# A change to a kernel

A Trainium2 kernel in raw Bass. Each change is traced through the code before it is run; then its result is given, and at the end why.

## The inputs

From the reference program:

~~~python
D_MODEL = 1024
BATCH = 1
SEQ = 4096
DEPTH = 1
CHUNK = 64
HEAD_DIM = 64
A_Q_HEADS = 8
A_KV_HEADS = 2
A_GROUP = A_Q_HEADS // A_KV_HEADS
A_WINDOW = 128
A_BACK_CHUNKS = A_WINDOW // CHUNK - 1
A_WIDTH = A_Q_HEADS * HEAD_DIM
A_KV_WIDTH = A_KV_HEADS * HEAD_DIM
B_HEADS = 8
B_BACK_CHUNKS = 8
B_MAX_REL = 128
B_WIDTH = B_HEADS * HEAD_DIM
N_BRANCHES = 2
ROT_DIM = HEAD_DIM // 4
ROPE_THETA = 500000.0
EPS = 1e-5
NEG_INF = -1e30
IN_SPLITS = [A_WIDTH, A_KV_WIDTH, A_KV_WIDTH, A_WIDTH,
             B_WIDTH, B_WIDTH, B_WIDTH, B_WIDTH,
             D_MODEL, D_MODEL]
IN_TOTAL = int(sum(IN_SPLITS))
kernel_name = "hybrid_swa_sink_chunked_relpos_block"
_drawn_inputs = setup_inputs
def setup_inputs(seed: int = 0) -> dict:
    key = jax.random.key(seed)
    ks = jax.random.split(key, 12)
    f32 = jnp.float32
    x = jax.random.normal(ks[0], (BATCH, SEQ, D_MODEL), f32)
    norm_g = 1.0 + 0.02 * jax.random.normal(ks[1], (DEPTH, D_MODEL), f32)
    w_in = jax.random.normal(ks[2], (DEPTH, D_MODEL, IN_TOTAL), f32) * D_MODEL ** -0.5
    a_sinks = 0.5 * jax.random.normal(ks[3], (DEPTH, A_Q_HEADS), f32)
    b_rel_bias = 0.1 * jax.random.normal(ks[4], (DEPTH, B_HEADS, 2 * B_MAX_REL + 1), f32)
    w_br_a = jax.random.normal(ks[5], (DEPTH, A_WIDTH, D_MODEL), f32) * A_WIDTH ** -0.5
    w_br_b = jax.random.normal(ks[6], (DEPTH, B_WIDTH, D_MODEL), f32) * B_WIDTH ** -0.5
    gate_bias = 0.02 * jax.random.normal(ks[7], (DEPTH, N_BRANCHES, D_MODEL), f32)
    w_out = jax.random.normal(ks[8], (DEPTH, D_MODEL, D_MODEL), f32) * D_MODEL ** -0.5
    final_g = 1.0 + 0.02 * jax.random.normal(ks[9], (D_MODEL,), f32)
    return {"x": x, "norm_g": norm_g, "w_in": w_in, "a_sinks": a_sinks,
            "b_rel_bias": b_rel_bias, "w_br_a": w_br_a, "w_br_b": w_br_b,
            "gate_bias": gate_bias, "w_out": w_out, "final_g": final_g}
def setup_inputs(seed=0):
    import zlib
    import numpy as np
    out = dict(_drawn_inputs(seed))
    spreads = {}
    factors = {'norm_g': 8.0, 'a_sinks': 8.0, 'b_rel_bias': 8.0, 'gate_bias': 8.0, 'final_g': 2.85}
    for name, (base, spread) in spreads.items():
        noise = np.random.default_rng([zlib.crc32(name.encode()), seed]).standard_normal(out[name].shape)
        drawn = base * np.exp(spread * noise) if base else spread * noise
        out[name] = __import__('jax').numpy.asarray(drawn.astype(out[name].dtype))
    for name, factor in factors.items():
        out[name] = (out[name] * factor).astype(out[name].dtype)
    return out
~~~

## The kernel

This version passes the check below. Parts that the changes do not touch are left out, as marked.

~~~python
import concourse.bass as bass
from concourse import mybir
import numpy as np
FP32 = mybir.dt.float32
FP32R = mybir.dt.float32r
BF16 = mybir.dt.bfloat16
ALU = mybir.AluOpType
ACT = mybir.ActivationFunctionType
AX = mybir.AxisListType
P = 128
D = 1024
KT = D // P
SEQ = 4096
BLK = 512
TT = BLK // P
NBLK = SEQ // BLK
HD = 64
HALF_ROT = HD // 8
PAIRS = 4
SETS = 2 * PAIRS
CHUNK = 64
A_KEYS = 2 * P
B_KEYS = 5 * P
B_HALF = B_KEYS // 2
BACK = B_KEYS // P - 1
NEG = -1e30
EPS = 1e-5
SCALE = HD ** -0.5
ORDER = [0, 4, 1, 5, 2, 6, 3, 7]
POS = {s: n for n, s in enumerate(ORDER)}
A_TURNS = [[(0, 0), (1, 0)], [(0, 1), (1, 1)], [(0, 2), (1, 2)], [(0, 3), (1, 3), (0, -1), (1, -1)]]
B_TURNS = [[(0, -1)], [(1, -1)], [(0, 0)], [(1, 0)], [(0, -2)], [(1, -2)], [(0, 1)], [(1, 1)],
           [(0, -3), (1, -3)], [(0, 2), (1, 2)], [(0, -4), (1, -4), (0, 3), (1, 3)]]
A_BURSTS = [[0], [1], [2], [3, -1]]
B_BURSTS = [[-1], [0], [-2], [1], [-3], [2], [-4, 3]]
A_OUT = (0, 1, 1, 0)
B_OUT = (0, 1, 0, 1, 0, 0, 1, 0, 0, 1, 0)
RING = 4
def turns_of(s):
    return A_TURNS if s < PAIRS else B_TURNS
def bursts_of(s):
    return A_BURSTS if s < PAIRS else B_BURSTS
def queries_of(s, j):
    back = 1 if s < PAIRS else BACK
    t0, t1 = max(j, 0), min(TT - 1, j + back)
    return t0, t1 - t0 + 1
def segments(s, u, first):
    out, col = [], 0
    for hh, j in turns_of(s)[u]:
        if first and j < 0:
            continue
        t0, n = queries_of(s, j)
        out.append((hh, j, t0, n, col))
        col += n * P
    assert col <= BLK
    return out
def weight_tiles():
    names = "k0 q0 v0 k4 q4 z0 q1 z4 k5 q5 z1 q2 z5 k6 q6 z2 q3 z6 k7 q7 z3 z7"
    tiles = [("vt", kk) for kk in range(O_TILES)] + [(t[0], int(t[1])) for t in names.split()]
    for d in range(AHEAD):
        tiles += [("ga", d), ("gb", d)]
    for d in range(KT):
        tiles.append(("br", d))
        if d + AHEAD < KT:
            tiles += [("ga", d + AHEAD), ("gb", d + AHEAD)]
    return tiles + [("o", e) for e in range(KT)]
AHEAD = 3
HALVES = 2
O_TILES = KT // HALVES
V_BANK = 1
SQUARED_AT = (4, 5, 8, 10)
SPREAD_AT = 12
BROADCAST_AT = 17
NORMED_AT = 18
TILES = weight_tiles()
NW = len(TILES)
assert NW % 2 == 0 and len(set(TILES)) == NW
O_BANKED = 2
A_BEATS = "T0 F G T1 V0 F H D T2 V1 S0 F E0 T3 V2 F S1 V3 F E1 F F S2 F E2 F F S3 F E3 F"
B_BEATS = "F T0 F G T1 F H D T2 V0 F T3 F T4 V1 S0 F T5 E0 F T6 V2 S1 F T7 E1 F T8 V3 S2 F T9 E2 V4 S3 T10 F E3 V5 F V6"
BEATS_QUARTERS = 12
NORM_AFTER = 4
EARLY = 1
ROW_PARTS = 4
SPLIT_AT = (3, 1)
KEPT = range(PAIRS - 1, SETS)
QUARTERS = 4
def block_plan():
    plan = []
    def tile(name, n):
        i = TILES.index((name, n))
        return [[("mm", i, c)] for c in range(QUARTERS - 1)] + [[("mm", i, QUARTERS - 1), ("job", name, n)]]
    def tiles(first, last):
        return [g for t in TILES[TILES.index(first):TILES.index(last) + 1] for g in tile(*t)]
    q, v, k4 = tile("q", 0), tile("v", 0), tile("k", 4)
    lead = [[("mm", n, c)] for n in range(O_TILES) for c in range(QUARTERS)]
    lead[0] = [("claim_v",), *lead[0]]
    lead[-1] = [*lead[-1], ("v_out",)]
    lead += [*tile("k", 0), q[0], [*q[1], ("rope_in_k", 0)], q[2], [("rope_k", 0), *q[3]],
             v[0], [*v[1], ("rope_in", 0)], v[2], [("rope", 0), *v[3]], [("turn_v", 0), *k4[0]], *k4[1:], *tile("q", 4)]
    for t in range(TT):
        at_ = QUARTERS * O_TILES + 15 + t
        lead[at_] = [("scores", 0, t), *lead[at_], ("exps", 0, t)]
        lead[2 * t + 1] = [*lead[2 * t + 1], ("square", t)]
        lead[2 * t + 7] = [*lead[2 * t + 7], ("finish", t)]
        lead[2 * t + 11] = [*lead[2 * t + 11], ("store", t)]
    for steps in lead:
        plan += steps
    fill = tiles(("z", 0), ("gb", AHEAD - 1))
    first_fill = TILES.index(("z", 0))
    for i in range(first_fill, TILES.index(("gb", AHEAD - 1)) + 1):
        name, s = TILES[i]
        at_ = QUARTERS * (i - first_fill + 1)
        if name == "q" and s < PAIRS:
            fill[at_] = [*fill[at_], ("rope_in", s)]
            fill[at_ + 3] = [("rope", s), *fill[at_ + 3]]
    fill += [[("mm", TILES.index(("br", 0)), 0)], [("mm", TILES.index(("br", 0)), 1), ("job", "ya", 0)]]
    for n, s in enumerate(ORDER):
        nxt = ORDER[n + 1] if n + 1 < SETS else None
        quarters = 0
        for beat in (A_BEATS if s < PAIRS else B_BEATS).split():
            kind, no = beat[0], int(beat[1:] or 0)
            if kind == "F":
                quarters += 1
                steps = fill.pop(0) if fill else []
                plan += steps
                open_ = any(x[0] == "mm" and (x[2] in (1, 2) or TILES[x[1]][0] == "br") for x in steps)
                if quarters >= NORM_AFTER and open_ and ("norm", s) not in plan:
                    plan.append(("norm", s))
            elif kind == "T":
                plan.append(("turn_p", s, no))
            elif kind == "V":
                plan.append(("values", s, no))
            elif kind == "S" and nxt is not None:
                plan.append(("scores", nxt, no))
            elif kind == "E" and nxt is not None:
                plan.append(("exps", nxt, no))
                if no == TT - 1 and nxt in KEPT:
                    plan.append(("keep_k", nxt))
            elif kind == "D":
# ... lines 141 to 200 left out
PLAN = block_plan()
def check_plan():
    assert [step[1] for step in PLAN if step[:1] == ("mm",) and step[2] == 0] == list(range(NW))
USES_ACC = ("job", "turn_v", "norm")
check_plan()
def numbered(steps, kinds):
    return {step: n for n, step in enumerate(s for s in steps if s[0] in kinds)}
BRANCH = (("job", "ya"), ("job", "yb"))
JOB = numbered([s for s in PLAN if s[:2] not in BRANCH], USES_ACC)
NJOB = len(JOB)
def accumulators():
    where, used, tiles, open_ = {}, [0, 0], 0, False
    for step in PLAN:
# ... lines 214 to 225 left out
        elif step in JOB:
# ... lines 227 to 233 left out
WHERE, ON_BANK = accumulators()
ROPE_NO = numbered(PLAN, ("rope_k", "rope"))
NROPE = PAIRS + 1
KEEP_NO = numbered(PLAN, ("keep_k", "keep_v"))
NKEEP = len(KEEP_NO)
NUNIT = 2 * SETS * TT
NTILE = SETS * TT
def turn_table(first):
    no, on = {}, [0, 0]
    for step in PLAN:
        if step[0] == "turn_p" and segments(step[1], step[2], first):
            engine = (A_OUT if step[1] < PAIRS else B_OUT)[step[2]]
            on[engine] += 1
            no[step[1:]] = (len(no), engine, on[engine])
    assert len(no) % RING == 0
    return no, on
FIRST_TURN, FIRST_ON = turn_table(True)
TURN, TURN_ON = turn_table(False)
def turns_for(s, v, first):
    table = FIRST_TURN if first else TURN
    return [(s, u) for u in range(len(turns_of(s)))
            if (s, u) in table and any(j in bursts_of(s)[v] for _, j, *_ in segments(s, u, first))]
def check_ring():
    for first, table in ((True, FIRST_TURN), (False, TURN)):
        done, at_ = {}, {}
        for i, step in enumerate(PLAN):
            if step[0] == "values":
                for turn in turns_for(step[1], step[2], first):
                    done[turn] = i
            elif step[0] == "turn_p":
                at_[step[1:]] = i
        order = list(table)
        for k, turn in enumerate(order):
            assert k < RING or done[order[k - RING]] < at_[turn], (first, turn)
check_ring()
def program(nc, x, x_t, w, near, far, sinks, norm_g, final_g, gate_b, rope_tab, eye, out):
    off = [(nc.sbuf_base + 63) // 64 * 64]
    def at(name, shape, dt, offset):
        return nc.alloc_sbuf_tensor_at(name, shape, dt, offset=offset)
    def sb(name, shape, dt=FP32):
        size = int(np.prod(shape[1:])) * (2 if dt == BF16 else 4)
        here = off[0]
        off[0] += (size + 63) // 64 * 64
        return at(name, shape, dt, here)
    h_hi = sb("h_hi", [P, KT, BLK], FP32R)
    h_lo = sb("h_lo", [P, KT, BLK], FP32R)
# ... lines 280 to 288 left out
    z0 = sb("z0", [P, BLK])
    z1_at = off[0]
    z = [z0, sb("z1", [P, BLK])]
    junk = at("junk", [P, D], BF16, z1_at)
    y_at = off[0]
    y_hi = sb("y_hi", [P, SETS, BLK], FP32R)
    y_lo = sb("y_lo", [P, SETS, BLK], FP32R)
    rows = at("rows", [P, TT, D], FP32, y_at)
    xt = at("xt", [P, KT, BLK], FP32, y_at + 4 * KT * BLK)
    m_at = off[0]
    m_hi = sb("m_hi", [P, KT, BLK], FP32R)
    m_lo = sb("m_lo", [P, KT, BLK], FP32R)
    probs_b = [at(f"probs_b{i}", [P, TT, B_KEYS], FP32, m_at + 4 * TT * B_KEYS * i) for i in range(2)]
    pt_at = m_at + 8 * TT * B_KEYS
    probs_t = [at(f"probs_t{i}", [P, BLK], FP32, pt_at + 4 * BLK * i) for i in range(RING)]
    pa_at = pt_at + 4 * BLK * RING
    assert pa_at + 4 * TT * A_KEYS <= off[0]
    y_lo_at = y_at + 4 * SETS * BLK
    pre = at("pre", [P, BLK], FP32, y_lo_at + 4 * BLK * 3)
    bias = sb("bias", [P, 9, A_KEYS])
    x_in0_at = off[0]
    x_in = [sb("x_in0", [P, D]), at("x_in1", [P, D], FP32, q_at)]
    probs_a = [at("probs_a0", [P, TT, A_KEYS], FP32, pa_at), at("probs_a1", [P, TT, A_KEYS], FP32, x_in0_at)]
    g_in = sb("g_in", [P, KT])
    g_out = sb("g_out", [P, D])
    cs = sb("cs", [P, 2, BLK])
    th = sb("th", [P, 2 * AHEAD, BLK])
    gate = sb("gate", [P, BLK])
    part_at = off[0]
    part = sb("part", [P, BLK])
    turned = at("turned", [P, BLK], FP32, part_at)
    whole_at = off[0]
    whole = sb("whole", [P, BLK])
    spread = at("spread", [P, TT, P], FP32, whole_at)
    ident = sb("ident", [P, P])
    rot = sb("rot", [P, BLK])
    far_sb = sb("far_sb", [P, 8])
    sink_sb = sb("sink_sb", [P, 8])
    gb_raw = sb("gb_raw", [P, 2 * KT])
    gb_half = sb("gb_half", [P, 2 * KT])
    sums = sb("sums", [P, 2, 2 * TT])
    negm = sb("negm", [P, 2, 2 * TT])
    mx = sb("mx", [P, 2])
    esink = sb("esink", [P, 2 * TT])
    den = sb("den", [P, 2 * TT])
    rden = sb("rden", [P, 2 * TT])
    ssq = sb("ssq", [P, 2, TT])
    var = sb("var", [P, 2, TT])
    rstd = sb("rstd", [P, 2, TT])
    mhalf = sb("mhalf", [P, TT])
    assert off[0] <= nc.sbuf_usable_end, (off[0], nc.sbuf_usable_end)
    acc = [nc.alloc_psum_tensor(f"acc{i}", [P, BLK], FP32) for i in range(2)]
    sc = [nc.alloc_psum_tensor(f"sc{i}", [P, 2, BLK], FP32) for i in range(2)]
    ps_pt = nc.alloc_psum_tensor("ps_pt", [P, BLK], FP32)
    ps_o = nc.alloc_psum_tensor("ps_o", [P, BLK], FP32)
# ... lines 344 to 348 left out
    sem = nc.alloc_semaphore
# ... lines 350 to 361 left out
    yb_read = sem("yb_read")
    x_spread = sem("x_spread")
    rstd_turned = sem("rstd_turned")
    xt_in = [sem(f"xt_in{i}") for i in range(2)]
    h_done = sem("h_done")
    o_used = sem("o_used")
    v_used = sem("v_used")
    v_out = [sem("v_out_act"), sem("v_out_dve")]
    o_full = sem("o_full")
    rows_added = sem("rows_added")
    scores_full = sem("scores_full")
    scores_shaped = sem("scores_shaped")
    max_ready = sem("max_ready")
    neg_ready = sem("neg_ready")
    probs_ready = sem("probs_ready")
    pt_full = sem("pt_full")
    pt_out = [sem("pt_out_act"), sem("pt_out_dve")]
    pair_valued = sem("pair_valued")
    rope_swapped = sem("rope_swapped")
    rope_cos = sem("rope_cos")
    rope_sin = sem("rope_sin")
    rope_done = sem("rope_done")
    cs_in = sem("cs_in")
    z_tanh = sem("z_tanh")
    sink_exp = sem("sink_exp")
    den_ready = sem("den_ready")
    rden_ready = sem("rden_ready")
    rows_ready = sem("rows_ready")
    y_whole = sem("y_whole")
    y_hi_done = sem("y_hi_done")
    y_done = sem("y_done")
    m_whole = sem("m_whole")
    m_hi_done = sem("m_hi_done")
    m_done = sem("m_done")
    kept = sem("kept")
    x_came = [sem(f"x_came{i}") for i in range(2)]
    x_ssq = sem("x_ssq")
    x_var = sem("x_var")
    x_rstd = sem("x_rstd")
    x_normed = sem("x_normed")
# ... lines 402 to 408 left out
    pool_waited = sem("pool_waited")
    zeroed = sem("zeroed")
    c_dve = sem("c_dve")
    N_CONSTS = 5
    ADDED = HALVES * TT - O_BANKED
    def x_tile(b, t):
        return rows[:, t, :] if isinstance(b, int) and b == 0 else x_in[t % 2][:, :]
    def xt_part(i):
        return slice(i * (KT // 2), (i + 1) * (KT // 2))
    def half_tile(half):
        return slice(half * (KT // 2) * P, (half + 1) * (KT // 2) * P)
    def split_at(step):
        half = SPLIT_AT.index(step[2])
        return step[1] + 2 - half, half
    def wait_full(eng, b, step):
        eng.wait_ge(acc_full, b * NJOB + (JOB[step] + 1))
    def wait_freed(eng, b, step):
        bank_, k = WHERE[step]
        eng.wait_ge(acc_free[bank_], b * ON_BANK[bank_] + (k + 1))
    def bank(step):
        return acc[WHERE[step][0]]
    def free(step):
        return acc_free[WHERE[step][0]]
    def tile_no(b, s, t):
        return b * NTILE + (POS[s] * TT + t)
    def unit(b, s, t, hh):
        return b * NUNIT + (POS[s] * 2 * TT + 2 * t + hh)
    def score_tile(s, hh, t):
        if s < PAIRS:
            return sc[hh][:, t % 2, 0:A_KEYS]
        return sc[hh][:, :, 0:B_HALF]
    def weights_of(s, hh, t):
        return (probs_a if s < PAIRS else probs_b)[hh][:, t, :]
    def head_no(s, hh):
        return s + PAIRS * hh if s < PAIRS else 2 * (s - PAIRS) + hh
    def a_begin(first, t):
        return P if first and t == 0 else CHUNK
    def wait_tile_loaded(eng, b, n):
        eng.wait_ge(w_in[n % 2], 16 * (b * (NW // 2) + (n // 2 + 1)))
    def early_half(n):
        name, idx = TILES[n]
        return name != "br" and not (name == "o" and idx % O_TILES == O_TILES - 1)
    NEARLY = sum(early_half(n) for n in range(NW))
    def wait_tile_used(eng, b, n, half):
# ... lines 453 to 459 left out
        elif name == "vt":
            eng.wait_ge(v_used, b * O_TILES + (idx + 1))
        elif name == "o":
            part_, kk = divmod(idx, O_TILES)
            if kk == O_TILES - 1:
                eng.wait_ge(o_full, b * (HALVES * TT) + TT * (part_ + 1))
            else:
                eng.wait_ge(o_used, b * (KT - HALVES) + (part_ * (O_TILES - 1) + kk + 1))
        else:
            wait_full(eng, b, ("job", name, idx))
    def wait_rows(eng, b):
        eng.wait_ge(rows_added, (b + 1) * ADDED)
        for t in range(O_BANKED):
            wait_freed(eng, b, ("claim_o", t))
    def turned_by(b, turn):
        if isinstance(b, int) and b == 0:
            return FIRST_TURN[turn][0] + 1
        return b * len(TURN) + (TURN[turn][0] + 1 + len(FIRST_TURN) - len(TURN))
    def turn_wait(eng, b, turn):
        if isinstance(b, int) and b == 0:
            _, engine, n = FIRST_TURN[turn]
            eng.wait_ge(pt_out[engine], n)
        else:
            _, engine, n = TURN[turn]
            eng.wait_ge(pt_out[engine], b * TURN_ON[engine] + (n + FIRST_ON[engine] - TURN_ON[engine]))
    def ring(first, turn):
        return probs_t[(FIRST_TURN if first else TURN)[turn][0] % RING]
    def wait_kept(eng, b, kind, s):
        eng.wait_ge(kept, (b - 1) * NKEEP + (KEEP_NO[(kind, s)] + 1))
    def blocks(eng, body):
        body(0, True, False)
        with eng.Fori(1, NBLK - 1) as b:
            body(b, False, False)
        body(NBLK - 1, False, True)
    blk = nc.Block()
    with blk as block:
        @block.sync
        def _(sp):
            def load_w(b, n):
                if n >= NW:
                    b, n = b + 1, n - NW
                g = b * NW + n
                if not (isinstance(b, int) and g < 2):
                    sp.wait_ge(w_split, 2 * g - 2)
                sp.dma_start(w_raw[n % 2][:, :], w[n]).then_inc(w_in[n % 2], 16)
            def load_x(b, t):
                sp.dma_start(x_in[t % 2][:, :], x[bass.ds(b * BLK + t * P, P), :]).then_inc(x_came[t % 2], 16)
            def load_xt(b, i):
                sp.dma_start(xt[:, xt_part(i), :],
                             x_t[bass.ds(b, 1), :, xt_part(i), :].rearrange("a p k t -> (a p) k t")).then_inc(xt_in[i], 16)
            def load_rows(b, part_):
                c = slice(part_ * (D // ROW_PARTS), (part_ + 1) * (D // ROW_PARTS))
                sp.dma_start(rows[:, :, c],
                             x[bass.ds(b * BLK, BLK), c].rearrange("(t p) d -> p t d", p=P)).then_inc(rows_in[part_], 16)
            def swap(b, step):
                wait_freed(sp, b, step)
                for h0 in (0, HD):
                    for to, src in ((h0, h0 + HALF_ROT), (h0 + HALF_ROT, h0)):
                        sp.dma_start(rot[to:to + HALF_ROT, :], pre[src:src + HALF_ROT, :]).then_inc(rope_swapped, 16)
            def store(b, t):
                sp.wait_ge(o_done, b * TT + (t + 1))
                sp.dma_start(out[bass.ds(b * BLK + t * P, P), :], rows[:, t, :]).then_inc(out_sent, 16)
            for t in range(TT):
                sp.dma_start(rows[:, t, :], x[t * P:(t + 1) * P, :]).then_inc(first_x_in[t], 16)
            sp.dma_start(g_in[:, :], norm_g).then_inc(norm_in, 16)
            sp.dma_start(ident[:, :], eye).then_inc(ident_in, 16)
            load_w(0, 0)
            for i in range(2):
                sp.dma_start(xt[:, xt_part(i), :], x_t[0][:, xt_part(i), :]).then_inc(xt_in[i], 16)
            load_w(0, 1)
            for dst, src in ((g_out[:, :], final_g), (bias[:, 0:8, :], near), (far_sb[:, :], far),
                             (sink_sb[:, :], sinks), (gb_raw[:, :], gate_b)):
                sp.dma_start(dst, src).then_inc(consts_in, 16)
            sp.dma_start(cs[:, :, :], rope_tab[0]).then_inc(cs_in, 16)
            sp.wait_ge(zeroed, 6)
            def body(b, first, last):
                for step in PLAN:
# ... lines 537 to 540 left out
                    elif step == ("scores", ORDER[-1], 0) and not last:
                        sp.wait_ge(rope_done, (b + 1) * NROPE)
                        sp.dma_start(cs[:, :, :], rope_tab[bass.ds(b + 1, 1)].rearrange("a p c t -> (a p) c t")).then_inc(cs_in, 16)
                    elif step[0] == "fetch_x" and not last:
                        t = step[1]
                        if t == 0:
                            sp.wait_ge(y_full, b * (2 * KT) + 2 * KT)
                        elif t >= 2:
                            sp.wait_ge(x_ssq, (b + 1) * TT + (t - 1))
                        load_x(b + 1, t)
                    elif step[0] == "fetch_xt" and not last:
                        load_xt(b + 1, step[1])
                    elif step[0] == "fetch_rows":
                        if step[1] == 0:
                            sp.wait_ge(y_full, b * (2 * KT) + 2 * KT)
                        load_rows(b, step[1])
                    elif step[0] == "store" and not first:
                        store(b - 1, step[1])
            blocks(sp, body)
            for t in range(TT):
                store(NBLK - 1, t)
            sp.wait_ge(out_sent, 16 * TT * NBLK)
        @block.gpsimd
        def _(pool):
            def hold(semaphore, count):
                pool.wait_ge(semaphore, count)
                pool.sem_inc(pool_waited, 1)
            pool.memset(mhalf[:, :], -0.5).then_inc(zeroed, 1)
            pool.memset(k_a[:, 0:P], 0.0).then_inc(zeroed, 1)
            pool.memset(v_a[:, 0, :], 0.0).then_inc(zeroed, 1)
            pool.memset(k_b[:, :, 0:BLK], 0.0).then_inc(zeroed, 1)
            pool.memset(v_b[:, 0:TT, :], 0.0).then_inc(zeroed, 1)
            pool.memset(rot[:, :], 0.0).then_inc(zeroed, 1)
            pool.wait_ge(zeroed, 6)
            def rsqrt(which, t, n, got, got_count, mid, done, count):
                hold(got, got_count)
                pool.tensor_scalar(var[:, which, t:t + n], ssq[:, which, t:t + n], 1.0 / D, EPS,
                                   ALU.mult, ALU.add).then_inc(mid, 1)
                hold(mid, count)
                pool.tensor_tensor(rstd[:, which, t:t + n], var[:, which, t:t + n], mhalf[:, 0:n],
                                   ALU.pow).then_inc(done, 1)
            def rsqrt_x(b):
                rsqrt(0, 0, TT, x_ssq, (b + 1) * TT, x_var, x_rstd, b + 1)
            def rsqrt_row(b, t):
                rsqrt(1, t, 1, o_ssq, b * TT + (t + 1), o_var, o_rstd, b * TT + (t + 1))
            def split_lo(b, n, half):
                if n >= NW:
                    b, n = b + 1, n - NW
                c = half_tile(half)
                pool.wait_ge(w_hi_done, b * (2 * NW) + (2 * n + half + 1))
                pool.tensor_tensor(w_lo[n % 2][:, c], w_raw[n % 2][:, c], w_hi[n % 2][:, c].bitcast(FP32),
                                   ALU.subtract).then_inc(w_split, 1)
            def roped(step):
                return k_a[:, P:P + BLK] if step[0].endswith("_k") else q[POS[step[1]] % 2][:, :]
            rsqrt_x(0)
            for half in range(3):
                split_lo(0, half // 2, half % 2)
            def body(b, first, last):
                for step in PLAN:
                    if step[0] == "mm" and step[2] in SPLIT_AT:
                        n, half = split_at(step)
                        if not (last and n >= NW):
                            split_lo(b, n, half)
                    elif step[0] == "keep_k" and not last:
                        s = step[1]
                        hold(scores_full, tile_no(b, s, TT - 1) + 1)
                        if s < PAIRS:
                            pool.tensor_copy(k_a[:, 0:P], k_a[:, BLK:BLK + P]).then_inc(kept, 1)
                        else:
                            pool.tensor_copy(k_b[:, s - PAIRS, 0:BLK], k_b[:, s - PAIRS, BLK:2 * BLK]).then_inc(kept, 1)
                    elif step[0] == "keep_v" and not last:
                        s = step[1]
                        hold(pair_valued, b * SETS + (POS[s] + 1))
                        if s < PAIRS:
                            pool.tensor_copy(v_a[:, 0, :], v_a[:, TT, :]).then_inc(kept, 1)
                        else:
                            c = (s - PAIRS) * P
                            pool.tensor_copy(v_b[:, 0:TT, c:c + P], v_b[:, TT:2 * TT, c:c + P]).then_inc(kept, 1)
                    elif step[0] in ("rope_in", "rope_in_k"):
                        job_ = ("job", "k" if step[0] == "rope_in_k" else "q", step[1])
                        bank_, k = WHERE[job_]
                        hold(acc_free[bank_], b * ON_BANK[bank_] + (k + 1))
                        if step[0] == "rope_in_k" and not first:
                            hold(kept, (b - 1) * NKEEP + (KEEP_NO[("keep_k", PAIRS - 1)] + 1))
                        pool.wait_ge(cs_in, 16 * (b + 1))
                        pool.tensor_tensor(roped(step), pre[:, :], cs[:, 0, :], ALU.mult).then_inc(rope_cos, 1)
                    elif step[0] in ("rope", "rope_k"):
                        no = ROPE_NO[step]
                        hold(rope_cos, b * NROPE + (no + 1))
                        pool.wait_ge(rope_swapped, b * (64 * NROPE) + 64 * (no + 1))
                        pool.tensor_tensor(rot[:, :], rot[:, :], cs[:, 1, :], ALU.mult).then_inc(rope_sin, 1)
                        pool.wait_ge(rope_sin, b * NROPE + (no + 1))
                        pool.tensor_tensor(roped(step), roped(step), rot[:, :], ALU.add).then_inc(rope_done, 1)
                    elif step[0] == "next_rstd" and not last:
                        rsqrt_x(b + 1)
                    elif step[0] == "finish" and not first:
                        rsqrt_row(b - 1, step[1])
            blocks(pool, body)
            for t in range(TT):
                rsqrt_row(NBLK - 1, t)
        @block.tensor
        def _(pe):
            pe.wait_ge(ident_in, 16)
            def claim(b, step):
                bank_, k = WHERE[step]
                if not (isinstance(b, int) and b == 0 and k == 0):
                    pe.wait_ge(acc_free[bank_], b * ON_BANK[bank_] + k)
            def wait_both(b, *jobs):
                early, late = sorted(jobs, key=lambda j: WHERE[j][1])
                wait_freed(pe, b, late)
                if WHERE[early][0] != WHERE[late][0]:
                    wait_freed(pe, b, early)
            def claim_with(b, step, source):
                claim(b, step)
                if WHERE[source][0] != WHERE[step][0]:
                    wait_freed(pe, b, source)
            def turn_rstd(b):
                pe.wait_ge(x_spread, b + 1)
                if not (isinstance(b, int) and b == 0):
                    pe.wait_ge(rows_added, (b - 1) * ADDED + 1)
                for t in range(TT):
                    mm = pe.transpose(ps_rstd[:, t * P:(t + 1) * P], spread[:, t, :], ident[:, :])
                mm.then_inc(rstd_turned, 1)
            turn_rstd(0)
            pe.wait_ge(zeroed, 6)
            def token_products(b, n, c):
                half, kk = divmod(TILES[n][1], O_TILES)
                closing = kk == O_TILES - 1
                if c % 2 == 0:
                    pe.wait_ge(w_split, b * (2 * NW) + (2 * n + (2 if closing else c // 2 + 1)))
# ... lines 671 to 694 left out
            def value_columns(b, first, n, c):
                kk = TILES[n][1]
                if c % 2 == 0:
                    pe.wait_ge(w_split, b * (2 * NW) + (2 * n + c // 2 + 1))
                    pe.wait_ge(h_done, b * KT + (2 * kk + c // 2 + 1))
                if n == 0 and c == 0 and not first:
                    pe.wait_ge(rows_added, (b - 1) * ADDED + TT)
# ... lines 702 to 746 left out
            def scores(b, first, s, t):
# ... lines 748 to 759 left out
                if t == 0:
                    if a_branch:
                        pe.wait_ge(rope_done, b * NROPE + (s + 2))
                        if not first:
                            wait_kept(pe, b, "keep_k", PAIRS - 1)
# ... lines 765 to 802 left out
            def values(b, first, s, v):
# ... lines 804 to 807 left out
                if js[0] == every[0]:
                    if s < PAIRS:
                        wait_freed(pe, b, ("turn_v", 0))
                    else:
                        for engine in range(2):
                            pe.wait_ge(v_out[engine], (2 - engine) * b + (2 - engine))
                    if not first:
                        wait_kept(pe, b, "keep_v", max(s, PAIRS - 1))
                    if not (first and POS[s] == 0):
                        pe.wait_ge(y_whole, b * SETS + POS[s])
# ... lines 818 to 831 left out
                if js[-1] == every[-1]:
                    mm.then_inc(pair_valued, 1)
            def turn_four(b, step, src):
                for c in range(4):
                    mm = pe.transpose(bank(step)[:, c * P:(c + 1) * P], src[:, c * P:(c + 1) * P], ident[:, :])
                mm.then_inc(acc_full, 1)
# ... lines 838 to 861 left out
        def _(act):
            def split_hi(b, n, half):
                if n >= NW:
                    b, n = b + 1, n - NW
                c = half_tile(half)
                wait_tile_loaded(act, b, n)
                if not (isinstance(b, int) and b == 0 and n < 2):
                    wait_tile_used(act, b, n - 2, half)
                act.activation(w_hi[n % 2][:, c], w_raw[n % 2][:, c], ACT.Copy).then_inc(w_hi_done, 1)
            def square_x(b, t):
                if isinstance(b, int) and b == 0:
                    act.wait_ge(first_x_in[t], 16)
                else:
                    act.wait_ge(x_came[t % 2], 16 * ((b - 1) * (TT // 2) + (t // 2 + 1)))
                if t:
                    act.wait_ge(x_ssq, b * TT + t)
                act.activation(junk[:, :], x_tile(b, t), ACT.Square,
                               accum_out=ssq[:, 0, t:t + 1]).then_inc(x_ssq, 1)
            def square_row(b, t):
                if t == 0:
                    wait_rows(act, b)
                else:
                    act.wait_ge(o_ssq, b * TT + t)
                act.activation(junk[:, :], rows[:, t, :], ACT.Square,
                               accum_out=ssq[:, 1, t:t + 1]).then_inc(o_ssq, 1)
            def h_part(b, k):
                act.wait_ge(x_normed, b * KT + (k + 1))
                act.activation(h_hi[:, k, :], xt[:, k, :], ACT.Copy).then_inc(h_hi_done, 1)
            for t in range(TT):
                square_x(0, t)
            for half in range(2):
                split_hi(0, 0, half)
            for k in range(KT):
                h_part(0, k)
            split_hi(0, 1, 0)
            def job_done(b, first, step):
                name, idx = step[1:]
                ps = bank(step)[:, :]
                wait_full(act, b, step)
                if name in ("k", "q") and idx < PAIRS:
                    no = ROPE_NO[("rope_k" if name == "k" else "rope", idx)]
                    if not (first and no == 0):
                        act.wait_ge(rope_done, b * NROPE + no)
                    act.activation(pre[:, :], ps, ACT.Copy,
                                   scale=SCALE if name == "q" else 1.0).then_inc(free(step), 1)
                elif name == "k":
                    if not first:
                        wait_kept(act, b, "keep_k", idx)
                    act.activation(k_b[:, idx - PAIRS, BLK:2 * BLK], ps, ACT.Copy).then_inc(free(step), 1)
                elif name == "q":
                    act.activation(q[POS[idx] % 2][:, :], ps, ACT.Copy, scale=SCALE).then_inc(free(step), 1)
                elif name == "v":
                    act.activation(turned[:, :], ps, ACT.Copy).then_inc(free(step), 1)
                elif name == "z":
                    act.activation(th[:, 0, :], ps, ACT.Tanh, scale=0.5).then_inc(z_tanh, 1)
                elif name in ("ga", "gb"):
                    i = ("ga", "gb").index(name)
                    if name == "ga" and idx == 0:
                        wait_freed(act, b, ("job", "z", ORDER[-1]))
                    act.activation(th[:, 2 * (idx % AHEAD) + i, :], ps, ACT.Tanh, scale=0.5,
                                   bias=gb_half[:, i * KT + idx:i * KT + idx + 1]).then_inc(free(step), 1)
            def body(b, first, last):
                for step in PLAN:
# ... lines 925 to 929 left out
                    elif kind == "v_out":
                        act.wait_ge(v_used, (b + 1) * O_TILES)
                        if not first:
                            wait_kept(act, b, "keep_v", SETS - 1)
                        for t in (0, 2):
                            act.activation(v_b[:, TT + t, :], ps_v[t], ACT.Copy).then_inc(v_out[0], 1)
                    elif kind == "merge_hi":
                        d = step[1]
                        act.wait_ge(m_whole, b * KT + (d + 1))
                        act.activation(m_hi[:, d, :], whole[:, :], ACT.Copy, scale=0.5).then_inc(m_hi_done, 1)
                    elif kind == "job" and step[1] not in ("ya", "yb"):
                        job_done(b, first, step)
# ... lines 942 to 951 left out
                    elif kind == "turn_p":
                        turn, parts = step[1:], segments(*step[1:], first)
                        if parts and TURN[turn][1] == 0:
                            n = sum(part_[3] for part_ in parts) * P
                            act.wait_ge(pt_full, turned_by(b, turn))
                            act.activation(ring(first, turn)[:, 0:n], ps_pt[:, 0:n], ACT.Copy).then_inc(pt_out[0], 1)
                    elif kind == "sink" and step[1] < PAIRS:
                        s = step[1]
# ... lines 960 to 965 left out
                    elif kind == "gate":
                        s = step[1]
                        act.wait_ge(y_whole, b * SETS + (POS[s] + 1))
                        if s == ORDER[0] and not first:
                            act.wait_ge(out_sent, b * (16 * TT))
                        act.activation(y_hi[:, s, :], whole[:, :], ACT.Copy).then_inc(y_hi_done, 1)
                    elif kind == "next_square" and not last:
                        square_x(b + 1, step[1])
# ... lines 974 to 981 left out
        def _(dve):
            def spread_rstd(b):
                dve.wait_ge(x_rstd, b + 1)
                if not (isinstance(b, int) and b == 0):
                    dve.wait_ge(m_done, b * KT)
                dve.tensor_scalar(spread[:, :, :], rstd[:, 0, :].unsqueeze(2).to_broadcast([P, TT, P]), 1.0, None,
                                  ALU.mult).then_inc(x_spread, 1)
            def norm_x(b, k):
                if k == 0:
                    dve.wait_ge(rstd_turned, b + 1)
                if k % (KT // 2) == 0:
                    dve.wait_ge(xt_in[k // (KT // 2)], 16 * (b + 1))
                dve.scalar_tensor_tensor(out=xt[:, k, :], in0=xt[:, k, :], scalar=g_in[:, k:k + 1],
                                         in1=ps_rstd[:, :], op0=ALU.mult, op1=ALU.mult).then_inc(x_normed, 1)
            def h_rest(b, k):
                dve.wait_ge(h_hi_done, b * KT + (k + 1))
                dve.tensor_tensor(h_lo[:, k, :], xt[:, k, :], h_hi[:, k, :].bitcast(FP32),
                                  ALU.subtract).then_inc(h_done, 1)
            def next_h(b, k):
                norm_x(b, k)
                if k:
                    h_rest(b, k - 1)
                if k == KT - 1:
                    h_rest(b, k)
            def finish(b, t):
                dve.wait_ge(o_rstd, b * TT + (t + 1))
                dve.scalar_tensor_tensor(out=rows[:, t, :], in0=rows[:, t, :], scalar=rstd[:, 1, t:t + 1],
                                         in1=g_out[:, :], op0=ALU.mult, op1=ALU.mult).then_inc(o_done, 1)
            spread_rstd(0)
            dve.wait_ge(norm_in, 16)
            for k in range(KT):
                next_h(0, k)
            dve.wait_ge(consts_in, 16 * N_CONSTS)
            dve.tensor_scalar(gb_half[:, :], gb_raw[:, :], 0.5, None, ALU.mult).then_inc(c_dve, 1)
            for h in range(8):
                dve.tensor_scalar(bias[:, h, :], bias[:, h, :], far_sb[:, h:h + 1], None,
# ... lines 1018 to 1023 left out
            def shape_scores(b, first, s, t, hh):
# ... lines 1025 to 1031 left out
                else:
# ... lines 1033 to 1041 left out
                    tab, dst = bias[:, head_no(s, hh), c:A_KEYS], s_[:, 1, near0 + c:B_HALF]
                dve.tensor_tensor(dst, dst, tab, ALU.add).then_inc(scores_shaped, 1)
            def row_max(b, s, t, hh):
                n, c = POS[s], 2 * t + hh
                nm = negm[:, n % 2, c:c + 1]
                dve.wait_ge(scores_shaped, unit(b, s, t, hh) + 1)
                if s >= PAIRS:
                    dve.tensor_reduce(nm, score_tile(s, hh, t), AX.XY, ALU.max, negate=True).then_inc(neg_ready, 1)
                    return
                head = head_no(s, hh)
                dve.tensor_reduce(mx[:, hh:hh + 1], score_tile(s, hh, t)[:, CHUNK:A_KEYS], AX.X, ALU.max).then_inc(max_ready, 1)
                dve.wait_ge(max_ready, b * (NUNIT // 2) + (n // 2 * 2 * TT + c + 1))
                dve.tensor_scalar(nm, mx[:, hh:hh + 1], sink_sb[:, head:head + 1], -1.0,
                                  ALU.max, ALU.mult).then_inc(neg_ready, 1)
            def job_done(b, first, step):
                name, idx = step[1:]
                if name == "z":
# ... lines 1059 to 1064 left out
                    dve.scalar_tensor_tensor(out=z[n % 2][:, :], in0=th[:, 0, :], scalar=1.0,
                                             in1=bank(step)[:, :],
                                             op0=ALU.add, op1=ALU.mult).then_inc(free(step), 1)
                elif name in ("ya", "yb"):
                    i = ("ya", "yb").index(name)
# ... lines 1070 to 1072 left out
                    dve.scalar_tensor_tensor(out=dst[:, :], in0=th[:, 2 * (idx % AHEAD) + i, :], scalar=1.0,
                                             in1=ps_y[i],
                                             op0=ALU.add, op1=ALU.mult).then_inc((ya_read, yb_read)[i], 1)
                    if i:
                        dve.wait_ge(ya_read, b * KT + (idx + 1))
                        dve.wait_ge(yb_read, b * KT + (idx + 1))
                        dve.tensor_tensor(whole[:, :], part[:, :], gate[:, :], ALU.add).then_inc(m_whole, 1)
            def body(b, first, last):
                for step in PLAN:
# ... lines 1082 to 1100 left out
                    elif kind == "v_out":
                        dve.wait_ge(v_used, (b + 1) * O_TILES)
                        if not first:
                            wait_kept(dve, b, "keep_v", SETS - 1)
                        dve.tensor_copy(v_b[:, TT + 3, :], ps_v[3]).then_inc(free(("claim_v",)), 1)
                        dve.tensor_copy(v_b[:, TT + 1, :], ps_v[1]).then_inc(v_out[1], 1)
                    elif kind == "denominators":
# ... lines 1108 to 1111 left out
                        if s < PAIRS:
                            dve.wait_ge(sink_exp, b * (2 * PAIRS) + (2 * s + 2))
                            dve.tensor_tensor(den[:, :], total, esink[:, :], ALU.add).then_inc(den_ready, 1)
                            dve.wait_ge(den_ready, b * PAIRS + (s + 1))
                            total = den[:, :]
                        dve.reciprocal(rden[:, :], total).then_inc(rden_ready, 1)
                        dve.wait_ge(rden_ready, b * SETS + (n + 1))
                        dve.tensor_scalar(part[:, :].rearrange("p (n c) -> p n c", c=HD),
                                          rden[:, :].unsqueeze(2).to_broadcast([P, 2 * TT, HD]), 0.5, None,
                                          ALU.mult).then_inc(rows_ready, 1)
                    elif kind == "norm":
                        s = step[1]
                        wait_full(dve, b, step)
                        dve.tensor_tensor(gate[:, :], bank(step)[:, :], z[POS[s] % 2][:, :],
                                          ALU.mult).then_inc(free(step), 1)
                    elif kind == "gate":
                        s = step[1]
                        dve.wait_ge(pair_valued, b * SETS + (POS[s] + 1))
                        wait_freed(dve, b, ("norm", s))
                        dve.tensor_tensor(whole[:, :], ps_o[:, :], gate[:, :], ALU.mult).then_inc(y_whole, 1)
                    elif kind == "merge_rest":
                        d = step[1]
                        dve.wait_ge(m_hi_done, b * KT + (d + 1))
                        dve.scalar_tensor_tensor(out=m_lo[:, d, :], in0=whole[:, :], scalar=0.5,
                                                 in1=m_hi[:, d, :].bitcast(FP32),
                                                 op0=ALU.mult, op1=ALU.subtract).then_inc(m_done, 1)
                    elif kind == "gate_rest":
                        s = step[1]
# ... lines 1140 to 1142 left out
                    elif kind == "add_rows":
# ... lines 1144 to 1150 left out
                        dve.tensor_tensor(dst, ps_tok[half][t], dst,
                                          ALU.add).then_inc(free(("claim_o", t)) if banked else rows_added, 1)
                    elif kind == "next_rstd" and not last:
                        spread_rstd(b + 1)
# ... lines 1155 to 1162 left out
    rot = HD // 4
# ... lines 1164 to 1175 left out
def kernel(x, norm_g, w_in, a_sinks, b_rel_bias, w_br_a, w_br_b, gate_bias, w_out, final_g):
# ... lines 1177 to 1183 left out
    def columns(name, n):
        if name in ("ga", "gb"):
            return starts[name] + n * P + np.arange(P)
        if n >= PAIRS:
            return starts[name + "b"] + (n - PAIRS) * P + np.arange(P)
        if name in ("k", "v"):
            return starts[name + "a"] + np.arange(P)
        return starts[name + "a"] + a_ch[n * P:(n + 1) * P]
# ... lines 1192 to 1223 left out
    args = {n: nc.dram_tensor(n, a.shape, mybir.dt.from_np(a.dtype), kind="ExternalInput").ap()
            for n, a in arrays.items()}
    args["out"] = nc.dram_tensor("out", (SEQ, D), FP32, kind="ExternalOutput").ap()
# ... lines 1227 to 1230 left out
~~~

## The check

Each version is built for the chip and then run in the instruction-level simulator with its race detector on. The run must end, and the outputs must be finite and agree with the reference within bounds. A version can fail by a data race, a semaphore race, a deadlock, NaN or inf, wrong values, a read of memory that it has not written, or a refusal by the build. The simulator fills memory that was never written with NaN and refuses most reads of bytes that still belong to an earlier tile.

## Change 1, to the kernel above

~~~diff
--- before.py
+++ after.py
@@ -76,8 +76,8 @@
 NW = len(TILES)
 assert NW % 2 == 0 and len(set(TILES)) == NW
 O_BANKED = 2
-A_BEATS = "T0 F G T1 V0 F H D T2 V1 S0 F E0 T3 V2 F S1 V3 F E1 F F S2 F E2 F F S3 F E3 F"
-B_BEATS = "F T0 F G T1 F H D T2 V0 F T3 F T4 V1 S0 F T5 E0 F T6 V2 S1 F T7 E1 F T8 V3 S2 F T9 E2 V4 S3 T10 F E3 V5 F V6"
+A_BEATS = "T0 F G T1 F H D T2 V0 V1 S0 F E0 T3 F F S1 V2 V3 F E1 F S2 F E2 F F S3 F E3 F"
+B_BEATS = "F T0 F G T1 F H D T2 F T3 F V0 V1 S0 T4 F T5 E0 F T6 V2 S1 F T7 E1 F T8 V3 S2 F T9 E2 V4 S3 T10 F E3 F V5 V6"
 BEATS_QUARTERS = 12
 NORM_AFTER = 4
 EARLY = 1
@@ -96,10 +96,10 @@
     lead = [[("mm", n, c)] for n in range(O_TILES) for c in range(QUARTERS)]
     lead[0] = [("claim_v",), *lead[0]]
     lead[-1] = [*lead[-1], ("v_out",)]
-    lead += [*tile("k", 0), q[0], [*q[1], ("rope_in_k", 0)], q[2], [("rope_k", 0), *q[3]],
-             v[0], [*v[1], ("rope_in", 0)], v[2], [("rope", 0), *v[3]], [("turn_v", 0), *k4[0]], *k4[1:], *tile("q", 4)]
+    lead += [*tile("k", 0), [*q[0], ("rope_in_k", 0)], q[1], [("rope_k", 0), *q[2]], q[3],
+             [*v[0], ("rope_in", 0)], v[1], [("rope", 0), *v[2]], v[3], [("turn_v", 0), *k4[0]], *k4[1:], *tile("q", 4)]
     for t in range(TT):
-        at_ = QUARTERS * O_TILES + 15 + t
+        at_ = QUARTERS * O_TILES + 16 + t
         lead[at_] = [("scores", 0, t), *lead[at_], ("exps", 0, t)]
         lead[2 * t + 1] = [*lead[2 * t + 1], ("square", t)]
         lead[2 * t + 7] = [*lead[2 * t + 7], ("finish", t)]
@@ -304,7 +304,7 @@
     pa_at = pt_at + 4 * BLK * RING
     assert pa_at + 4 * TT * A_KEYS <= off[0]
     y_lo_at = y_at + 4 * SETS * BLK
-    pre = at("pre", [P, BLK], FP32, y_lo_at + 4 * BLK * 3)
+    pre = [at(f"pre{i}", [P, BLK], FP32, y_lo_at + 4 * BLK * n) for i, n in enumerate((3, 6))]
     bias = sb("bias", [P, 9, A_KEYS])
     x_in0_at = off[0]
     x_in = [sb("x_in0", [P, D]), at("x_in1", [P, D], FP32, q_at)]
@@ -321,7 +321,7 @@
     whole = sb("whole", [P, BLK])
     spread = at("spread", [P, TT, P], FP32, whole_at)
     ident = sb("ident", [P, P])
-    rot = sb("rot", [P, BLK])
+    rot = [sb("rot0", [P, BLK]), at("rot1", [P, BLK], FP32, y_lo_at + 4 * BLK * 7)]
     far_sb = sb("far_sb", [P, 8])
     sink_sb = sb("sink_sb", [P, 8])
     gb_raw = sb("gb_raw", [P, 2 * KT])
@@ -377,9 +377,10 @@
     pt_full = sem("pt_full")
     pt_out = [sem("pt_out_act"), sem("pt_out_dve")]
     pair_valued = sem("pair_valued")
-    rope_swapped = sem("rope_swapped")
+    rope_swapped = [sem(f"rope_swapped{i}") for i in range(2)]
     rope_cos = sem("rope_cos")
     rope_sin = sem("rope_sin")
+    rot_zeroed = sem("rot_zeroed")
     rope_done = sem("rope_done")
     cs_in = sem("cs_in")
     z_tanh = sem("z_tanh")
@@ -512,10 +513,11 @@
                 sp.dma_start(rows[:, :, c],
                              x[bass.ds(b * BLK, BLK), c].rearrange("(t p) d -> p t d", p=P)).then_inc(rows_in[part_], 16)
             def swap(b, step):
+                i = ROPE_NO[("rope_k" if step[1] == "k" else "rope", step[2])] % 2
                 wait_freed(sp, b, step)
                 for h0 in (0, HD):
                     for to, src in ((h0, h0 + HALF_ROT), (h0 + HALF_ROT, h0)):
-                        sp.dma_start(rot[to:to + HALF_ROT, :], pre[src:src + HALF_ROT, :]).then_inc(rope_swapped, 16)
+                        sp.dma_start(rot[i][to:to + HALF_ROT, :], pre[i][src:src + HALF_ROT, :]).then_inc(rope_swapped[i], 16)
             def store(b, t):
                 sp.wait_ge(o_done, b * TT + (t + 1))
                 sp.dma_start(out[bass.ds(b * BLK + t * P, P), :], rows[:, t, :]).then_inc(out_sent, 16)
@@ -570,7 +572,7 @@
             pool.memset(v_a[:, 0, :], 0.0).then_inc(zeroed, 1)
             pool.memset(k_b[:, :, 0:BLK], 0.0).then_inc(zeroed, 1)
             pool.memset(v_b[:, 0:TT, :], 0.0).then_inc(zeroed, 1)
-            pool.memset(rot[:, :], 0.0).then_inc(zeroed, 1)
+            pool.memset(rot[0][:, :], 0.0).then_inc(zeroed, 1)
             pool.wait_ge(zeroed, 6)
             def rsqrt(which, t, n, got, got_count, mid, done, count):
                 hold(got, got_count)
@@ -601,6 +603,9 @@
                         n, half = split_at(step)
                         if not (last and n >= NW):
                             split_lo(b, n, half)
+                    if step == ("mm", TILES.index(("k", 0)), 0):
+                        hold(h_done, (b + 1) * KT)
+                        pool.memset(rot[1][:, :], 0.0).then_inc(rot_zeroed, 1)
                     elif step[0] == "keep_k" and not last:
                         s = step[1]
                         hold(scores_full, tile_no(b, s, TT - 1) + 1)
@@ -623,14 +628,15 @@
                         if step[0] == "rope_in_k" and not first:
                             hold(kept, (b - 1) * NKEEP + (KEEP_NO[("keep_k", PAIRS - 1)] + 1))
                         pool.wait_ge(cs_in, 16 * (b + 1))
-                        pool.tensor_tensor(roped(step), pre[:, :], cs[:, 0, :], ALU.mult).then_inc(rope_cos, 1)
+                        no = ROPE_NO[(step[0].replace("_in", ""), step[1])]
+                        pool.tensor_tensor(roped(step), pre[no % 2][:, :], cs[:, 0, :], ALU.mult).then_inc(rope_cos, 1)
                     elif step[0] in ("rope", "rope_k"):
                         no = ROPE_NO[step]
                         hold(rope_cos, b * NROPE + (no + 1))
-                        pool.wait_ge(rope_swapped, b * (64 * NROPE) + 64 * (no + 1))
-                        pool.tensor_tensor(rot[:, :], rot[:, :], cs[:, 1, :], ALU.mult).then_inc(rope_sin, 1)
+                        pool.wait_ge(rope_swapped[no % 2], b * (64 * (3 - no % 2)) + 64 * (no // 2 + 1))
+                        pool.tensor_tensor(rot[no % 2][:, :], rot[no % 2][:, :], cs[:, 1, :], ALU.mult).then_inc(rope_sin, 1)
                         pool.wait_ge(rope_sin, b * NROPE + (no + 1))
-                        pool.tensor_tensor(roped(step), roped(step), rot[:, :], ALU.add).then_inc(rope_done, 1)
+                        pool.tensor_tensor(roped(step), roped(step), rot[no % 2][:, :], ALU.add).then_inc(rope_done, 1)
                     elif step[0] == "next_rstd" and not last:
                         rsqrt_x(b + 1)
                     elif step[0] == "finish" and not first:
@@ -900,9 +906,11 @@
                 wait_full(act, b, step)
                 if name in ("k", "q") and idx < PAIRS:
                     no = ROPE_NO[("rope_k" if name == "k" else "rope", idx)]
-                    if not (first and no == 0):
-                        act.wait_ge(rope_done, b * NROPE + no)
-                    act.activation(pre[:, :], ps, ACT.Copy,
+                    if not first or no >= 2:
+                        act.wait_ge(rope_done, b * NROPE + max(no - 1, 0))
+                    if no == 1:
+                        act.wait_ge(rot_zeroed, b + 1)
+                    act.activation(pre[no % 2][:, :], ps, ACT.Copy,
                                    scale=SCALE if name == "q" else 1.0).then_inc(free(step), 1)
                 elif name == "k":
                     if not first:
~~~

### Trace

1. Hunks in order.
- Beats: `A_BEATS` and `B_BEATS` move V, F, S0, S1 and T4.
- Lead: `rope_in_k`, `rope_k`, `rope_in` and `rope` each come one quarter earlier; the first pair's scores move from 31+t to 32+t.
- SBUF: `pre` becomes two tiles at y_lo slots 3 and 6; `rot` becomes `rot0` (own space) and `rot1` (y_lo slot 7).
- Semaphores: `rope_swapped` becomes two; `rot_zeroed` is new.
- SP `swap`: indexes by rope number mod 2.
- Pool: memset of `rot[0]` at start, a per-block memset of `rot[1]`, and parity indexing in the rope steps.
- ACT: the wait before writing `pre` becomes `max(no - 1, 0)`, plus `rot_zeroed` at no 1.

2. Does the beat text keep its counts? In A the F's are: after T0, after T1, after S0, two after T3, after V3, after E1, after S2, two after E2, after S3, after E3: 12. In B: one at the start, then after T0, T1, T2, T3, T4, E0, S1, E1, S2, T10, E3: 12. Both match `BEATS_QUARTERS = 12`. The fill therefore keeps its order, and `quarters >= NORM_AFTER` meets the same quarters. D still precedes the fourth F in each, so `norm` follows `denominators`.

3. Does `check_ring` hold? Steady blocks have 4·4 + 4·11 = 60 turns and the first has 4·4 + 4·6 = 40; both divide by 4. In steady B, T0..T3 need the four turns of the preceding A, all valued. T4 and T5 need T0 and T1, used by V0, which now stands just before S0 and T4. T6 and T7 need T2 and T3 (V1, earlier). T8 and T9 need V2, which precedes T7. T10 needs T6 (V3, before S2). The next A's T0..T3 need T7..T10, closed by V3..V6 at the end of B. First block: B has T2, T3, T6, T7, T9, T10; T6 and T7 need A's T2 and T3, T9 and T10 need T2 and T3 of the same B (V1). The assertion holds.

4. Does each V follow its turns, and each S the exponentials freeing its score tile? A: V0 V1 follow T0 T1; V2 V3 follow T2 T3. B: V0 V1 follow T3; V2 follows T5; V3 T7; V4 T8; V5 and V6 T9 and T10. During A the next pair is B, whose `score_tile` takes both banks, so S1 must follow E0: the order is S0, E0, S1, E1, S2, E2, S3, E3 in both strings. G precedes V0, so `pe.wait_ge(y_whole, ...)` has its producer earlier in PLAN. Bodies of `scores` and `values` are partly left out, but no relative order that the printed waits need is reversed.

5. Lead list: 16 value quarters, k0 at 16..19, q0 20..23, v0 24..27, k4 28..31, q4 32..35: length 36. Scores at 32+t reach index 35, in range. PE `scores` waits `rope_done` 2, produced by `rope` at index 26. Scores t=2 need exponentials t=0 at index 32; the q4 job at 35 comes after. q1 overwrites `q[0]` in the fill, and its `acc_full` follows the PE's in-order scores of pair 0. No cycle appears.

6. Can the earlier rope steps stop Pool before a split that their own inputs need? `rope_in_k` at index 20 now precedes the split at (5,1), which is tile 6 half 1. It waits for ACT to free k0, at index 19; PE's k0 needs tile 4, whose last half was split at (3,1). `rope_k` opens index 22, still after (5,1); the old place, opening 23, had the same splits before it. `rope` opens 26, after (6,1), likewise. The hidden SP and ACT loop lines cannot be read, but the printed dependences of these steps point to earlier PLAN places.

7. What lies under `pre1` and `rot1`? `xt` starts at y_at + 4·KT·BLK = y_at + 16384, exactly `y_lo_at`. So slots 6 and 7 are also `xt[:, 6]` and `xt[:, 7]`. `rows` is 16384 bytes over y_hi and does not reach them. Is the memset of `rot1` early? It is held by `hold(h_done, (b + 1) * KT)`: eight `h_rest` per block, each after `h_hi_done`, so DVE and ACT reads of `xt` are over; `xt` itself was loaded behind `y_full`. Block 0: the prologue gives 8. Block 3: 32. Block 7: 64, from block 6's next_h. For `pre1`, ACT writes after `acc_full` of q0, whose products consume h, and after `rot_zeroed`.

8. When does y_lo reclaim the slots? With the printed y_hi index `s`, slot 6 belongs to pair 6 (position 5), slot 7 to pair 7, slot 3 to pair 3 (position 6). The last user of `pre1` and `rot1` is rope 3 (q2), at fill 31, inside position 2. `scores` of s=2 wait `rope_done` b·5+4, hence rope 3; pairs 6 and 7 are scored later by the PE, and their gates wait `pair_valued`. Rope 4 (`pre0`) is closed by the scores of s=3 in position 5. The exact y_lo lines are partly left out, but any write for those pairs follows their gate.

9. The SP swap and counts: parity 0 has ropes 0, 2, 4 (192 per block), parity 1 has 1, 3 (128). The wait uses `64 * (3 - no % 2)`: 192 and 128. In block 2, rope 3 waits 256+128 = 384, exactly its increments. The Trainium skill says an intermediate count of a shared DMA semaphore proves nothing; here each wait needs all four DMAs of 16. Could rope 2's DMAs mix with rope 0's? ACT writes `pre[0]` for no 2 after `rope_done` ≥ 5b+1, which follows Pool's wait for rope 0, and SP issues after that free. No 3 waits 5b+2, no 4 waits 5b+3, no 0 and 1 wait 5b. In block 0, ropes 0 and 1 have no earlier user.

10. Is a rope's `rot` still read when the next swap writes it? The same `rope_done` counts cover the final add. Rope 1's swap follows `rot_zeroed` ≥ b+1 through ACT's free. Rows outside the swap stay 0, being zero times the table; `rot1` is zeroed again every block, after y_lo and `xt` have overwritten it.

11. Pool control flow: the new `if` heads the elif chain; step ("mm", 4, 0) is no SPLIT_AT quarter, and split steps match no later branch. `zeroed` still gets six. Pool touches only SBUF. ACT waiting at index 23 needs Pool's memset at 16, which needs only the previous block's h. SBUF space does not grow.

12. Weighing: no printed line leaves a conflict. The riskiest new access is the per-block memset of `rot1` over `xt[:, 7]`, closed by `hold(h_done, (b + 1) * KT)`, with `rot_zeroed` closing it towards the swap. Unread lines of the plan and accumulator code leave a small remainder. The forecast is that the version passes.

Verdict before the run: it passes the check (chance of passing: 88 in 100).

### Result

The version passed the check. It also gave the right result on a Trainium2 chip.

## Why change 1 passed

A near version failed with a semaphore race:

~~~text
SemaphoreRace: SP (I-149) increments semaphore 138:rope_swapped from 64 to 80 and is not ordered after Pool (I-1138)'s wait for it >= 64, which can be met by SP (I-142) (incremented it to 16), SP (I-143) (incremented it to 32), SP (I-144) (incremented it to 48), SP (I-145) (incremented it to 64) and also by SP (I-143) (incremented it to 32), SP (I-144) (incremented it to 48), SP (I-145) (incremented it to 64) and this update: on hardware the wait may pass after either.
~~~

From that version to this one:

~~~diff
--- before.py
+++ after.py
@@ -378,5 +378,5 @@
     pt_out = [sem("pt_out_act"), sem("pt_out_dve")]
     pair_valued = sem("pair_valued")
-    rope_swapped = sem("rope_swapped")
+    rope_swapped = [sem(f"rope_swapped{i}") for i in range(2)]
     rope_cos = sem("rope_cos")
     rope_sin = sem("rope_sin")
@@ -518,5 +518,5 @@
                 for h0 in (0, HD):
                     for to, src in ((h0, h0 + HALF_ROT), (h0 + HALF_ROT, h0)):
-                        sp.dma_start(rot[i][to:to + HALF_ROT, :], pre[i][src:src + HALF_ROT, :]).then_inc(rope_swapped, 16)
+                        sp.dma_start(rot[i][to:to + HALF_ROT, :], pre[i][src:src + HALF_ROT, :]).then_inc(rope_swapped[i], 16)
             def store(b, t):
                 sp.wait_ge(o_done, b * TT + (t + 1))
@@ -634,5 +634,5 @@
                         no = ROPE_NO[step]
                         hold(rope_cos, b * NROPE + (no + 1))
-                        pool.wait_ge(rope_swapped, b * (64 * NROPE) + 64 * (no + 1))
+                        pool.wait_ge(rope_swapped[no % 2], b * (64 * (3 - no % 2)) + 64 * (no // 2 + 1))
                         pool.tensor_tensor(rot[no % 2][:, :], rot[no % 2][:, :], cs[:, 1, :], ALU.mult).then_inc(rope_sin, 1)
                         pool.wait_ge(rope_sin, b * NROPE + (no + 1))
@@ -907,6 +907,6 @@
                 if name in ("k", "q") and idx < PAIRS:
                     no = ROPE_NO[("rope_k" if name == "k" else "rope", idx)]
-                    if not (first and no < 2):
-                        act.wait_ge(rope_done, b * NROPE + no - 1)
+                    if not first or no >= 2:
+                        act.wait_ge(rope_done, b * NROPE + max(no - 1, 0))
                     if no == 1:
                         act.wait_ge(rot_zeroed, b + 1)
~~~

It could most easily have broken at the swaps' completion count. With `pre` and `rot` doubled, ACT no longer holds rope 1 behind rope 0: `if not first or no >= 2` skips the wait in block 0, and later blocks ask only `max(no - 1, 0)`. In the earlier kernel `act.wait_ge(rope_done, b * NROPE + no)` kept one swap in flight. Now rope 1's DMAs can be in flight while Pool still waits for rope 0's.

The near version counted both on one `rope_swapped`. The message shows Pool (I-1138) waiting for 64, met by I-142 to I-145, or by I-143 to I-145 with I-149, which is likely a DMA of rope 1's swap. The wait could then pass with one of rope 0's strips not landed.

`rope_swapped[i]` gives each parity its own count. Two swaps of one parity stay ordered: rope 2's `pre[0]` write waits for `rope_done` at 5b+1, after Pool's wait for rope 0. The totals, 192 and 128 per block, match `64 * (3 - no % 2)`.

The rule comes from the message; the Trainium skill's page on DMA agrees that two DMAs in flight on one semaphore can pass a wait early and asks for one semaphore per in-flight slot.

The trace in hindsight. The forecast was right. Step 9 decided it: it split the counts by parity, recounted 384 for rope 3 of block 2, and tested whether rope 2 could mix with rope 0. That closes the risk the near run shows, although it does not say that ropes 0 and 1 overlap and would collide on one semaphore.

Step 2's total of 12 is right.

Steps 4, 6 and 8 leaned partly on left-out bodies; the pass settles those doubts for the simulator, and the stated chip run gave the right result.

To carry over. When a change double-buffers a DMA's target and relaxes the wait that kept one transfer in flight, check that each buffer has its own completion semaphore, that its per-loop total matches the increments, and that reuse of one buffer still follows the wait on its earlier transfer.
